# A change to a kernel

A Trainium2 kernel in raw Bass. Each change is traced through the code before it is run; then its result is given, and at the end why.

## The inputs

From the reference program:

~~~python
D_MODEL = 1024
BATCH = 1
SEQ = 128
DEPTH = 2
DEC_BATCH = 1
DEC_SEQ = 256
PAST_LEN = 128
GRID_W = 64
N_MIXERS = 2
N_CONV_LAYERS = (DEPTH + 1) // 2
N_DN_LAYERS = DEPTH // 2
D_FF = 2816
CONV_WIDTH = 31
DN_HEADS = 8
DN_DK = 128
DN_DV = 128
DN_QK = DN_HEADS * DN_DK
DN_VD = DN_HEADS * DN_DV
DN_PROJ = 2 * DN_QK + 2 * DN_VD + 4 * DN_HEADS
DN_SHORT_CONV = 3
DN_CHUNK = 64
N_MOD = 9
DEEPNORM_ALPHA = (2.0 * DEPTH) ** 0.25
DEEPNORM_BETA = (8.0 * DEPTH) ** -0.25
LN_EPS = 1e-5
kernel_name = "hybrid_conv_deltanet_flow_step"
_drawn_inputs = setup_inputs
def setup_inputs(seed: int = 0) -> dict:
    key = jax.random.key(seed)
    ks = jax.random.split(key, 32)
    f32 = jnp.float32
    nrm = lambda i, shape, s: jax.random.normal(ks[i], shape, f32) * s
    d = D_MODEL
    dt = jnp.exp(jax.random.uniform(ks[24], (N_DN_LAYERS, 2, DN_HEADS), f32, np.log(1e-3), np.log(1e-1)))
    return {
        "x_prompt": nrm(0, (BATCH, SEQ, d), 1.0),
        "x_sample": nrm(1, (DEC_BATCH, DEC_SEQ, d), 1.0),
        "state_delta": nrm(2, (DEC_BATCH, N_DN_LAYERS, 2, DN_HEADS, DN_DK, DN_DV), 0.3),
        "c": nrm(3, (DEC_BATCH, d), 1.0),
        "c_ctx": nrm(4, (d,), 1.0),
        "w_mod": nrm(5, (DEPTH, d, N_MOD * d), 0.5 * d ** -0.5),
        "b_mod": nrm(6, (DEPTH, N_MOD * d), 0.02),
        "ln_g": 1.0 + nrm(7, (DEPTH, 3, d), 0.02),
        "ln_b": nrm(8, (DEPTH, 3, d), 0.02),
        "ffn_w_in": nrm(9, (DEPTH, 2, d, 2 * D_FF), d ** -0.5),
        "ffn_w_out": nrm(10, (DEPTH, 2, D_FF, d), DEEPNORM_BETA * D_FF ** -0.5),
        "cv_w1": nrm(11, (N_CONV_LAYERS, d, 2 * d), d ** -0.5),
        "cv_b1": nrm(12, (N_CONV_LAYERS, 2 * d), 0.02),
        "cv_dw": nrm(13, (N_CONV_LAYERS, CONV_WIDTH, d), CONV_WIDTH ** -0.5),
        "cv_dwb": nrm(14, (N_CONV_LAYERS, d), 0.02),
        "cv_ln_g": 1.0 + nrm(15, (N_CONV_LAYERS, d), 0.02),
        "cv_ln_b": nrm(16, (N_CONV_LAYERS, d), 0.02),
        "cv_w2": nrm(17, (N_CONV_LAYERS, d, d), DEEPNORM_BETA * d ** -0.5),
        "cv_b2": nrm(18, (N_CONV_LAYERS, d), 0.02),
        "dn_w_in": nrm(19, (N_DN_LAYERS, d, DN_PROJ), d ** -0.5),
        "dn_conv": nrm(20, (N_DN_LAYERS, DN_SHORT_CONV, 2 * DN_QK + DN_VD), DN_SHORT_CONV ** -0.5),
        "dn_a_log": jnp.log(jax.random.uniform(ks[21], (N_DN_LAYERS, 2, DN_HEADS), f32, 1.0, 16.0)),
        "dn_dt_bias": jnp.log(jnp.expm1(dt)),
        "dn_norm_g": 1.0 + nrm(22, (N_DN_LAYERS, DN_DV), 0.02),
        "dn_w_out": nrm(23, (N_DN_LAYERS, DN_VD, d), DEEPNORM_BETA * DN_VD ** -0.5),
    }
def setup_inputs(seed=0):
    import zlib
    import numpy as np
    out = dict(_drawn_inputs(seed))
    spreads = {}
    factors = {'cv_b1': 8.0,
     'cv_dwb': 8.0,
     'cv_ln_g': 31.196,
     'cv_ln_b': 30.938,
     'cv_b2': 8.0,
     'dn_norm_g': 58.929}
    for name, (base, spread) in spreads.items():
        noise = np.random.default_rng([zlib.crc32(name.encode()), seed]).standard_normal(out[name].shape)
        drawn = base * np.exp(spread * noise) if base else spread * noise
        out[name] = __import__('jax').numpy.asarray(drawn.astype(out[name].dtype))
    for name, factor in factors.items():
        out[name] = (out[name] * factor).astype(out[name].dtype)
    return out
~~~

## The kernel

This version passes the check below. Parts that the changes do not touch are left out, as marked.

~~~python
import numpy as np
import concourse.bass as bass
from concourse import mybir
F32 = mybir.dt.float32
F32R = mybir.dt.float32r
I32 = mybir.dt.int32
ACT = mybir.ActivationFunctionType
ALU = mybir.AluOpType
ds = bass.ds
P = 128
D = 1024
KC = D // P
DEPTH = 2
DFF = 2816
FC = DFF // P
TP, TS = 128, 256
T = TP + TS
NT = T // P
GW = 64
TAPS = 31
H = 8
ALPHA = (2.0 * DEPTH) ** 0.25
LN_EPS = 1e-5
GROUPS = ((0, 0, TP), (1, TP, T))
RING = 4
DN_BLOCKS = 32
UNITS = (2 * FC + 3 * KC, 2 * KC + KC, 2 * FC + 3 * KC, 2 * FC + 3 * KC, DN_BLOCKS + KC, 2 * FC + 3 * KC)
UNIT0 = tuple(sum(UNITS[:s]) for s in range(6))
FFN_THIRDS = ((0, 8), (8, 15), (15, 22))
COL_BMOD = (0, P)
COL_LNG, COL_LNB = 72, P + 72
COL_DW = 2 * P
COL_C = 3 * P + 120
COL_DNCONV = 4 * P
COL_B1, COL_DWB, COL_CLNG, COL_CLNB, COL_B2, COL_CCTX = (4 * P + n for n in (72, 88, 96, 104, 112, 120))
MOD_FIRST = 2
MOD_BESIDE_IN = {0: 5, 2: 5}
MOD_BESIDE_OUT = {0: 2, 2: 2, 3: 2}
MOD_COLS = 32
MW = D // 4
def program(nc, x_prompt, x_sample, state_delta, c, c_ctx, w_mod, b_mod, ln_g, ln_b, ffn_w_in, ffn_w_out,
# ... lines 42 to 46 left out
    with ctx:
        def sb(name, shape, dt=F32, where=ctx):
            return where.enter_context(nc.sbuf_tensor(name, shape, dt))
        def sem(name):
            return ctx.enter_context(nc.semaphore(name))
# ... lines 52 to 69 left out
        begun = sb("begun", [P, 4])
        r_sum = sb("r_sum", [P, T])
        square = sb("square", [P, 4, T])
        k_head = sb("k_head", [P, T])
        rstd = sb("rstd", [P, T])
        with ExitStack() as region:
            mod_raw = sb("mod_raw", [P, 4, D], F32, region)
        with ExitStack() as region:
            qk_decay = sb("qk_decay", [P, 2, NT, P], F32, region)
            step_p = sb("step_p", [P, 2, NT, P], F32, region)
            v_beta = sb("v_beta", [P, 2, NT, P], F32, region)
            k_decay = sb("k_decay", [P, 2, 2, P], F32, region)
            u_sb = sb("u_sb", [P, 2, P], F32, region)
            s_old = sb("s_old", [P, 2, P], F32, region)
            s_new = sb("s_new", [P, 2, P], F32, region)
            s_out = sb("s_out", [P, 2, P], F32, region)
        sb("mod_raw_place", [P, 4, D])
        with ExitStack() as region:
            act_hi = sb("act_hi", [P, FC, T], F32R, region)
            act_lo = sb("act_lo", [P, FC, T], F32R, region)
            silu_g = sb("silu_g", [P, 2, T], F32, region)
            act_full = sb("act_full", [P, 2, T], F32, region)
        with ExitStack() as region:
            x_rows = sb("x_rows", [P, NT, D], F32, region)
            table = sb("table", [P, 5, P], F32, region)
        with ExitStack() as region:
            HALF = TAPS // 2
            GR = TS // GW
# ... lines 98 to 140 left out
        q_decay = square[:, 2:4, :]
        q_head = rstd
        inv = h_full[:, 0:2, :].rearrange("p d (t c) -> p d t c", c=P)
        inv_t = h_full[:, 2:4, :].rearrange("p d (t c) -> p d t c", c=P)
        SCAN = ((0, 1, 2), (0, 2, 1))
        LEVELS = 7
        def every_other(ap, n, side):
            if len(ap.shape) == 2:
                return ap.rearrange("p (a s c) -> p a s c", s=2, c=1 << n)[:, :, side]
            return ap.rearrange("p t (a s c) -> p t a s c", s=2, c=1 << n)[:, :, :, side]
        bank = [ctx.enter_context(nc.psum_tensor(f"bank{n}", [P, 512], F32)) for n in range(8)]
        mean_ps, var_ps = bank[4], bank[5]
        mod_ps = bank[6][:, 0:MW]
        mod_turned_ps = bank[7][:, 0:2 * P]
        consts = sem("consts")
        table_in = [sem(f"table_in{n}") for n in range(5)]
        x_in = [sem(f"x_in{n}") for n in range(NT)]
        turned = sem("turned")
        table_out = sem("table_out")
        cond_ready = sem("cond_ready")
        w_in = [sem(f"w_in{n}") for n in range(RING)]
        w_hi_ready = sem("w_hi_ready")
        w_lo_ready = sem("w_lo_ready")
        unit_used = sem("unit_used")
        mod_in = [sem(f"mod_in{n}") for n in range(4)]
        mod_used = sem("mod_used")
        mod_copied = sem("mod_copied")
# ... lines 168 to 193 left out
        state_in = sem("state_in")
# ... lines 195 to 209 left out
        sel_ready = sem("sel_ready")
        norm_spread = sem("norm_spread")
        rows_spread = sem("rows_spread")
# ... lines 213 to 228 left out
        t_joined = sem("t_joined")
        ks_ready = sem("ks_ready")
        x_set = sem("x_set")
        u_ready = sem("u_ready")
        u_copied = sem("u_copied")
        s_added = sem("s_added")
        s_stored = sem("s_stored")
        s_updated = sem("s_updated")
        o_added = sem("o_added")
# ... lines 238 to 260 left out
        def in_view(w, cols):
            return w.rearrange("(k p) (b m) -> p k b m", p=P, m=P) if cols else w
# ... lines 263 to 265 left out
        def norm_of(s):
            return s + (s > 0)
        squares_at = [square[:, n] for n in range(4)] + [h_full[:, n] for n in range(4)]
        ADDS = ((0, 1), (2, 3), (0, 2))
        DN_CONSTS = 15 + 6 * LEVELS
        GATE_A_BETA = 5
        LAST_UNIT = UNIT0[stages - 1] + UNITS[stages - 1]
        def mod_col(s):
            return 72 * (s // 3) + 24 * (s % 3)
        def ffn_of(s):
            return ffn_w_in[s // 3, (s % 3) // 2], ffn_w_out[s // 3, (s % 3) // 2]
# ... lines 277 to 280 left out
        def in_slices(q):
            return (range(0, 2), *(range(n, n + 1) for n in range(2, KC)), range(0))[q]
        def out_slices(s, q):
            return range(q, q + 1) if s in MOD_BESIDE_OUT and q < KC else range(0)
        @block.sync
        def _(sp):
            def load_unit(u, slot, src, chunks=8, first=False):
                if not first:
                    sp.wait_ge(w_hi_ready, u - RING + 1)
                    sp.wait_ge(w_lo_ready, u - RING + 1)
                sp.dma_start(w_raw[:, slot, 0:chunks], src).then_inc(w_in[slot], 16)
            def load_mod(g0, i, k, first=False):
                if not first:
                    sp.wait_ge(mod_used, KC * i + (KC * g0 + k - 3))
                src = w_mod[g0 // 9, k * P:(k + 1) * P, ds(i * D + g0 % 9 * D, D)]
                sp.dma_start(mod_raw[:, k % 4], src).then_inc(mod_in[k % 4], 16)
            def ffn_in_units(s, pair, eighth=0, beside=None, first=False, which=range(4)):
                wv = ffn_of(s)[0].rearrange("(k p) m -> p k m", p=P)
                for j in range(4):
                    col = (j % 2) * DFF + (j // 2) * P
                    if j in which:
                        load_unit(UNIT0[s] + 4 * pair + j, j, wv[:, :, ds(pair * (2 * P) + col, P)], first=first)
                    if beside is not None:
                        for k in in_slices(eighth + j):
                            load_mod(mod_in_chunk[s], beside, k)
# ... lines 306 to 405 left out
            def lower_h(k):
                for o in range(KC):
                    pool.wait_ge(h_hi_ready, KC * k + o + 1)
                    pool.tensor_tensor(h_lo[:, o], h_full[:, o % 4], h_hi[:, o].bitcast(F32), ALU.subtract).then_inc(h_lo_ready, 1)
            def sum_squares(norm):
                for j, (a, b) in enumerate(ADDS):
                    if j < 2:
                        pool.wait_ge(squared, KC * norm + 2 * j + 2)
                    else:
                        pool.wait_ge(sum_g, 3 * norm + 2)
                    pool.tensor_tensor(squares_at[a], squares_at[a], squares_at[b], ALU.add).then_inc(sum_g, 1)
# ... lines 417 to 431 left out
                def each(instruction):
                    done[0] += 1
                    instruction.then_inc(dn_consts, 1)
                    pool.wait_ge(dn_consts, done[0])
# ... lines 436 to 508 left out
        def _(act):
            def upper_w(u, slot, lap):
                if not (isinstance(u, int) and u < RING):
                    act.wait_ge(unit_used, u - RING + 1)
                act.wait_ge(w_in[slot], lap * 16)
                act.activation(w_hi[:, slot], w_raw[:, slot], ACT.Copy).then_inc(w_hi_ready, 1)
            def upper_h(k, o):
                act.wait_ge(h_ready, KC * k + o + 1)
                act.activation(h_hi[:, o], h_full[:, o % 4], ACT.Copy).then_inc(h_hi_ready, 1)
            def squares(norm, src):
                for o in range(KC):
                    act.wait_ge(centred, KC * norm + o + 1)
                    act.activation(squares_at[o], src[:, o], ACT.Square).then_inc(squared, 1)
                act.wait_ge(var_added, norm + 1)
                act.activation(rstd[:, :], var_ps[:, 0:T], ACT.Sqrt, bias=eps[:, :]).then_inc(dev_ready, 1)
            def delta_on_scalar(u0):
# ... lines 525 to 529 left out
                act.wait_ge(dn_small_in, 64)
                act.activation(w_ab_hi[:, :, :], w_ab[:, :, :], ACT.Copy).then_inc(w_ab_ready, 1)
                for b in range(H + 1):
                    if b < H:
# ... lines 534 to 539 left out
                    if b:
                        act.wait_ge(v_turned, b)
                        act.activation(v_tok[:, :, b - 1], bank[6 + (b - 1) % 2][:, 0:T].rearrange("p (t c) -> p t c", c=P),
                                       ACT.Copy).then_inc(v_stored, 1)
                for j in range(H):
                    for b in range(4 * j, 4 * j + 4) if j < 4 else ():
# ... lines 546 to 561 left out
                    if j == 2:
# ... lines 563 to 569 left out
                        act.activation(beta[:, :, :], ab[:, :, 2 * H:4 * H], ACT.Sigmoid).then_inc(gate_a, 1)
                act.activation(begun[:, 3:4], eps[:, :], ACT.Copy).then_inc(head_done, 1)
                with act.Fori(0, H) as h:
                    for d in range(2):
                        act.wait_ge(diff_ready, 2 * h + d + 1)
                        act.activation(decay[:, d], qk_decay[:, d], ACT.Exp).then_inc(decay_ready, 1)
                    for d in range(2):
                        act.activation(qk_decay[:, d], qk_decay[:, d], ACT.Exp).then_inc(decay_ready, 1)
                    for d in range(2):
                        act.activation(q_decay[:, d, TP:T], bank[2 + d][:, TP:T], ACT.Exp).then_inc(q_exp_ready, 1)
                    for n in range(1, LEVELS):
                        for d in range(2):
                            act.wait_ge(p_ready, h * (2 * LEVELS) + 2 * n + d + 1)
                            act.activation(every_other(step_p[:, d], n, d), every_other(bank[d][:, 0:T].rearrange("p (t c) -> p t c", c=P), n, d), ACT.Copy).then_inc(p_copied, 1)
                        if n < LEVELS - 1:
                            for d in range(2):
                                act.wait_ge(inv_turned, h * (2 * (LEVELS - 2)) + 2 * (n - 1) + d + 1)
                                act.activation(every_other(inv[:, d], n + 1, d),
                                               every_other(bank[2 + d][:, 0:T].rearrange("p (t c) -> p t c", c=P), n + 1, d), ACT.Copy).then_inc(inv_copied, 1)
                    for k in range(NT):
                        for d in range(2):
                            act.wait_ge(u_ready, 6 * h + 2 * k + d + 1)
                            if k:
                                act.wait_ge(o_added, 6 * h + 2 * (k - 1) + d + 1)
                            act.activation(u_sb[:, d], bank[2 + d][:, 0:P], ACT.Copy).then_inc(u_copied, 1)
                        if k == 0:
                            act.wait_ge(state_in, 16 * h + 16)
                            for d in range(2):
                                act.wait_ge(s_added, 4 * h + d + 1)
                                act.activation(s_out[:, d], bank[4 + d][:, 0:P], ACT.Copy).then_inc(s_stored, 1)
                    act.wait_ge(o_added, 6 * h + 6)
                    act.activation(o_all[:, ds(h, 1)], bank[6][:, 0:T].unsqueeze(1), ACT.Copy).then_inc(head_done, 1)
                act.wait_ge(head_done, H + 1)
                for h in range(H):
                    if h >= 4:
                        act.wait_ge(o_summed, h - 3)
                    act.activation(square[:, h % 4], o_all[:, h], ACT.Square).then_inc(o_squared, 1)
                act.wait_ge(o_summed, H)
                act.activation(qk_norm[0:H, :], bank[4][0:H, 0:T], ACT.Sqrt, scale=1.0 / P, bias=eps[0:H, :]).then_inc(o_norm_ready, 1)
                for o in range(KC):
                    act.wait_ge(o_gated, H + o + 1)
                    act.activation(h_hi[:, o], h_full[:, o % 4], ACT.Copy).then_inc(o_hi, 1)
                for o in range(KC):
                    u = u0 + DN_BLOCKS + o + RING
# ... lines 614 to 624 left out
            for s in range(stages):
                u0 = UNIT0[s]
                if is_ffn[s]:
                    f0 = FC * ffns[s]
                    with act.Fori(0, FC // 2) as i:
                        for q in range(2):
                            act.wait_ge(unit_used, u0 + 4 * i + 2 * q + 2)
                            act.activation(silu_g[:, q], bank[2 + q][:, 0:T], ACT.Silu).then_inc(silu_ready, 1)
                            act.wait_ge(act_ready, f0 + 2 * i + q + 2)
                            act.activation(act_hi[:, ds(2 * i + q, 1)], act_full[:, ds(q, 1)], ACT.Copy).then_inc(act_hi_ready, 1)
                            for j in range(2):
                                upper_w(u0 + 4 * i + 2 * q + j + RING, 2 * q + j, i + (u0 // RING + 2))
# ... lines 637 to 644 left out
                elif s == 1:
                    for o in range(KC):
# ... lines 647 to 651 left out
                        for tap in (range(16), range(16, TAPS))[o % 2]:
# ... lines 653 to 658 left out
                            else:
                                if n > 3:
                                    act.wait_ge(tap_g, n - 3)
                                act.activation(row_prod[:, n % 4], src, ACT.Copy, scale=w).then_inc(row_tap, 1)
                            if tap in (4, 12, 20, 28):
                                u = u0 + 2 * o + (tap in (12, 28)) + RING
                                upper_w(u, u % RING, u // RING + 1)
                    squares(1, conv)
                    for o in range(KC):
# ... lines 668 to 672 left out
                        act.wait_ge(conv_act, o + 1)
                        act.activation(h_hi[:, o], conv_full[:, o % 4], ACT.Copy).then_inc(conv_hi, 1)
                    for o in range(KC):
                        u = u0 + 2 * KC + o
# ... lines 677 to 694 left out
        def _(dve):
            def lower_w(u, slot):
                dve.wait_ge(w_hi_ready, u + 1)
                dve.tensor_tensor(w_lo[:, slot], w_raw[:, slot], w_hi[:, slot].bitcast(F32), ALU.subtract).then_inc(w_lo_ready, 1)
            def copy_mod(g0, i):
                dve.wait_ge(mod_used, KC * i + KC * (g0 + 1))
                dve.tensor_copy(mod_rows, mod_ps).then_inc(mod_copied, 1)
            def store_mod(g0, i):
                dve.wait_ge(mod_turned, i + g0 + 1)
                pairs = lambda ap: ap.rearrange("p (j e) c -> p j e c", e=2)
                src = mod_turned_ps.rearrange("p (e j c) -> p j e c", e=2, j=4)[:, :, :, 0:2]
                bias = params[:, ds(KC * i + (COL_BMOD[g0 // 9] + g0 % 9 * KC), KC)].unsqueeze(2).to_broadcast([P, KC, 2])
                dve.tensor_tensor(pairs(mod[:, ds(KC * i + KC * g0, KC), :]), src, pairs(bias), ALU.add).then_inc(mod_ready, 1)
            def scale_of(k):
                dve.wait_ge(mod_ready, 3 * k + 2)
                dve.tensor_scalar(scale1[:, :, :], mod[:, mod_col(k) + KC:mod_col(k) + 2 * KC, :], 1.0, None,
                                  ALU.add).then_inc(small, 1)
            def fold(s):
                scale_of(s + 1)
                dve.wait_ge(small, 2 * s + 3)
                of_norm = lambda col: params[:, col + s * KC:col + (s + 1) * KC].unsqueeze(2).to_broadcast([P, KC, 2])
                dve.tensor_tensor(h_scale[:, :, :], scale1[:, :, :], of_norm(COL_LNG), ALU.mult).then_inc(folded, 1)
                dve.tensor_tensor(h_shift[:, :, :], scale1[:, :, :], of_norm(COL_LNB), ALU.mult).then_inc(folded, 1)
                dve.wait_ge(folded, 3 * s + 2)
                dve.tensor_tensor(h_shift[:, :, :], h_shift[:, :, :], mod[:, mod_col(s + 1):mod_col(s + 1) + KC, :], ALU.add).then_inc(folded, 1)
            def modulate(k, o, src, scale, shift):
                if KC * k + o >= 4:
                    dve.wait_ge(h_lo_ready, KC * k + o - 3)
                for g, a, b in GROUPS:
                    last = dve.tensor_scalar(h_full[:, o % 4, a:b], src[:, o, a:b], scale[:, o, g:g + 1],
                                             shift[:, o, g:g + 1], ALU.mult, ALU.add)
                last.then_inc(h_ready, 1)
            def deviation(norm, src, mean_there, count, meanwhile=None):
                dve.wait_ge(mean_there, count)
                for o in range(KC):
# ... lines 730 to 760 left out
                    def add_tap(chain, out, src, tap, bias=None):
                        nonlocal taps
                        if chain not in last:
                            ops = (ALU.mult, ALU.add) if bias is not None else (ALU.mult,)
                            dve.tensor_scalar(out, src, tap_w(tap), bias, *ops).then_inc(tap_v, 1)
                        else:
                            dve.wait_ge(tap_v, last[chain])
                            dve.scalar_tensor_tensor(out, src, tap_w(tap), out, ALU.mult, ALU.add).then_inc(tap_v, 1)
                        taps += 1
                        last[chain] = taps
# ... lines 771 to 791 left out
            def delta_on_vector(u0):
# ... lines 793 to 851 left out
                dve.wait_ge(gate_v, 14)
                def select(h, ahead):
                    one = lambda rows, n: (ident[0:rows, ahead:ahead + n * H].rearrange("p (n c) -> p n c", c=H)[:, :, ds(h, 1)]
                                           .to_broadcast([rows, n, P]))
                    dve.tensor_copy(sel_qk[:, :, :], one(2 * H, 2))
                    dve.tensor_copy(sel_row[:, :, :], one(4 * H, 4)).then_inc(sel_ready, 1)
                select(0, 0)
                tiles = lambda ap: ap[:, 0:T].rearrange("p (t c) -> p t c", c=P)
                with dve.Fori(0, H) as h:
                    dve.wait_ge(norm_spread, h + 1)
                    dve.tensor_tensor(k_head[:, :].unsqueeze(1), qk[:, ds(h + H, 1)], bank[0][:, 0:T].unsqueeze(1), ALU.mult).then_inc(qk_ready, 1)
                    dve.tensor_tensor(q_head[:, :].unsqueeze(1), qk[:, ds(h, 1)], bank[1][:, 0:T].unsqueeze(1), ALU.mult).then_inc(qk_ready, 1)
                    dve.wait_ge(rows_spread, h + 1)
                    for d in range(2):
                        for t in range(NT):
                            last = dve.scalar_tensor_tensor(qk_decay[:, d, t], bank[2 + d][:, t * P:(t + 1) * P], g_col[:, t, ds(h + d * H, 1)],
                                                            never[:, d], ALU.subtract, ALU.add)
                        last.then_inc(diff_ready, 1)
                    dve.wait_ge(kk_ready, h + 1)
                    for d in range(2):
                        dve.wait_ge(decay_ready, 4 * h + d + 1)
                        dve.scalar_tensor_tensor(decay[:, d], decay[:, d], -1.0, tiles(bank[6]), ALU.mult, ALU.mult).then_inc(a_step, 1)
                    for d in range(2):
                        dve.wait_ge(a_step, 4 * h + d + 1)
                        dve.tensor_tensor(decay[:, d], decay[:, d], tiles(bank[4 + d]), ALU.mult).then_inc(a_step, 1)
                    for n in range(LEVELS):
                        for d in range(2):
# ... lines 879 to 881 left out
                            if n == 0:
                                dve.wait_ge(inv_begun, h + 1)
                                dve.wait_ge(a_step, 4 * h + 2 + d + 1)
                                dve.wait_ge(p_ready, h * (2 * LEVELS) + d + 1)
                                dve.memset(carrier[:, 2 * n + d:2 * n + d + 1], 0.0)
                                dve.copy_predicated(inv_there, there, every_other(decay[:, d], n, 1 - d))
                                dve.copy_predicated(inv_here, here, every_other(tiles(bank[d]), n, d)).then_inc(t_joined, 1)
                            else:
                                dve.wait_ge(t_ready, h * (2 * (LEVELS - 1)) + 2 * (n - 1) + d + 1)
                                dve.memset(carrier[:, 2 * n + d:2 * n + d + 1], 0.0)
                                last = dve.copy_predicated(inv_there, there, every_other(tiles(bank[4 + d]), n, 1 - d))
                                last.then_inc(t_joined, 1)
                        if n == 1:
                            dve.wait_ge(k_turned, h + 1)
# ... lines 896 to 901 left out
                        if n == 2:
# ... lines 903 to 905 left out
                            for d in range(2):
                                dve.wait_ge(q_exp_ready, 2 * h + d + 1)
                                dve.tensor_tensor(q_decay[:, d, TP:T], q_decay[:, d, TP:T], q_head[:, TP:T], ALU.mult).then_inc(q_decay_ready, 1)
                        if n == 3:
                            select(h, 1)
                    dve.wait_ge(v_beta_ready, h + 1)
                    for k in (1, 2):
                        for d in range(2):
                            t = SCAN[d][k]
                            dve.wait_ge(ks_ready, 4 * h + 2 * (k - 1) + d + 1)
                            dve.scalar_tensor_tensor(v_beta[:, d, t], bank[d][:, 0:P], minus_beta_g[:, t, ds(h + d * H, 1)],
                                                     v_beta[:, d, t], ALU.mult, ALU.add).then_inc(x_set, 1)
                        if k == 1:
                            for d in range(2):
                                dve.wait_ge(s_added, 4 * h + 2 + d + 1)
                                dve.scalar_tensor_tensor(s_new[:, d], s_old[:, d], tot_decay[:, SCAN[d][1], ds(h + d * H, 1)],
                                                         bank[4 + d][:, 0:P], ALU.mult, ALU.add).then_inc(s_updated, 1)
                dve.wait_ge(head_done, H + 1)
                for h in range(H):
# ... lines 925 to 953 left out
            for s in range(stages):
# ... lines 955 to 957 left out
                    def in_pair(pair, beside=None):
                        for q in range(2):
                            if q and beside is not None:
                                copy_mod(mod_in_chunk[s], beside)
                            dve.wait_ge(silu_ready, f0 + 2 * pair + q + 1)
                            dve.tensor_tensor(act_full[:, q], silu_g[:, q], bank[q][:, 0:T], ALU.mult).then_inc(act_ready, 1)
                            dve.wait_ge(act_hi_ready, f0 + 2 * pair + q + 1)
                            dve.tensor_tensor(act_lo[:, ds(2 * pair + q, 1)], act_full[:, ds(q, 1)],
                                              act_hi[:, ds(2 * pair + q, 1)].bitcast(F32), ALU.subtract).then_inc(act_lo_ready, 1)
                            for j in range(2):
                                lower_w(u0 + 4 * pair + 2 * q + j + RING, 2 * q + j)
# ... lines 969 to 983 left out
                dve.tensor_scalar(gate[:, :, :], mod[:, mod_col(s) + 2 * KC:mod_col(s) + 3 * KC, :],
                                  0.5 if is_ffn[s] else 1.0, None, ALU.mult).then_inc(small, 1)
                dve.wait_ge(small, 2 * s + 2)
                dve.wait_ge(r_scaled, s + 1)
                def add_gated(done, count, o, ps):
                    dve.wait_ge(done, count)
                    for g, a, b in GROUPS:
                        last = dve.scalar_tensor_tensor(r[:, ds(o, 1), a:b], ps[:, a:b].unsqueeze(1), gate[:, ds(o, 1), g:g + 1],
                                                        r[:, ds(o, 1), a:b], ALU.mult, ALU.add)
                    last.then_inc(r_ready, 1)
                if is_ffn[s]:
                    v0 = u0 + 2 * FC
                    def out_body(i, units):
                        for q in range(12):
                            if q % 3 == 2:
                                add_gated(unit_used, v0 + 12 * i + q + 1, 4 * i + q // 3, bank[(q // 3) % 2])
                            if q < units:
                                lower_w(v0 + 12 * i + q + RING, q % RING)
                            if s in MOD_BESIDE_OUT and q == KC:
                                copy_mod(mod_out_chunk[s], i)
                            if s in MOD_BESIDE_OUT and q == KC + 2:
                                store_mod(mod_out_chunk[s], i)
# ... lines 1006 to 1025 left out
                def normalise(o):
                    dve.tensor_tensor(r[:, o], r[:, o], rstd[:, :], ALU.mult).then_inc(normed, 1)
# ... lines 1028 to 1041 left out
        def _(pe):
            def split_product(ps, w_slot, k, a_hi, a_lo, start, stop):
                pe.matmul(ps, w_hi[:, w_slot, k], a_hi, start=start, stop=False)
                pe.matmul(ps, w_hi[:, w_slot, k], a_lo, start=False, stop=False)
                return pe.matmul(ps, w_lo[:, w_slot, k], a_hi, start=False, stop=stop)
            def unit(u, slot, ps, hi, lo, chunks, first=True, last=True):
                pe.wait_ge(w_lo_ready, u + 1)
                for n, k in enumerate(chunks):
                    mm = split_product(ps, slot, n, hi[:, k], lo[:, k], first and n == 0, last and n == len(chunks) - 1)
                mm.then_inc(unit_used, 1)
            def units_of_input(u, slots, ready, count):
                pe.wait_ge(w_lo_ready, u + 2)
                for k in range(KC):
                    pe.wait_ge(ready, count + k + 1)
                    for slot, ps in slots:
                        mm = split_product(ps[:, 0:T], slot, k, h_hi[:, k], h_lo[:, k], k == 0, k == KC - 1)
                        if k == KC - 1:
                            mm.then_inc(unit_used, 1)
            def variance(norm):
                for j, done in enumerate((sum_g, sum_v)):
                    pe.wait_ge(done, 3 * norm + 3)
                    mm = pe.matmul(var_ps[:, 0:T], mean_w[:, :], squares_at[4 * j], start=(j == 0), stop=(j == 1))
                mm.then_inc(var_added, 1)
            def mod_slice(g0, i, k):
                if k == 0 and not (isinstance(i, int) and g0 + i == 0):
                    pe.wait_ge(mod_copied, i + g0)
                pe.wait_ge(mod_in[k % 4], i * 32 + (32 * g0 + 16 * (k // 4 + 1)))
                for j in range(4):
                    mm = pe.matmul(mod_ps[MOD_COLS * j:MOD_COLS * (j + 1), :], cond[:, k, :], mod_raw[:, k % 4, MW * j:MW * (j + 1)],
                                   start=(k == 0), stop=(k == KC - 1))
                mm.then_inc(mod_used, 1)
            def turn_mod(g0, i):
                if not (isinstance(i, int) and g0 + i == 0):
                    pe.wait_ge(mod_ready, i + g0)
                pe.wait_ge(mod_copied, i + g0 + 1)
                for e in range(2):
                    mm = pe.transpose(mod_turned_ps[:, e * P:(e + 1) * P], mod_rows[:, e * P:(e + 1) * P], ident[:, :])
                mm.then_inc(mod_turned, 1)
            def delta_on_tensor(u0):
# ... lines 1081 to 1101 left out
                for j in range(H):
# ... lines 1103 to 1125 left out
                    if j == 6:
# ... lines 1127 to 1129 left out
                        for d in range(2):
                            pe.matmul(cols[:, :, d * H:(d + 1) * H], tri[:, d], log_a[:, :, d * H:(d + 1) * H], start=True, stop=True)
                        pe.matmul(bank[6][:, 0:6 * H], ones[:, :], log_a[:, :, :].rearrange("p t c -> p (t c)"), start=True, stop=True).then_inc(gate_t, 1)
                        pe.wait_ge(silu_done, 3 * H + 5)
                        pe.wait_ge(gate_v, 8)
# ... lines 1135 to 1137 left out
                        mm.then_inc(gate_t, 1)
                pe.wait_ge(gate_v, 13)
                pe.wait_ge(qk_norm_ready, 4)
                def spread(ps, sel, hi, lo):
                    pe.matmul(ps[:, 0:T], sel, hi, start=True, stop=False)
                    return pe.matmul(ps[:, 0:T], sel, lo, start=False, stop=True)
                def spread_norms():
                    spread(bank[0], sel_qk[:, 1], qk_rnorm_hi[:, :], qk_rnorm_lo[:, :])
                    spread(bank[1], sel_qk[:, 0], qk_rnorm_hi[:, :], qk_rnorm_lo[:, :]).then_inc(norm_spread, 1)
                def spread_rows():
                    for n in range(4):
                        mm = spread(bank[2 + n], sel_row[:, n], rows_hi[:, :], rows_lo[:, :])
                    mm.then_inc(rows_spread, 1)
                pe.wait_ge(sel_ready, 1)
                pe.wait_ge(silu_done, 4 * H)
                spread_norms()
                spread_rows()
                with pe.Fori(0, H) as h:
                    pe.wait_ge(qk_ready, 2 * h + 2)
                    pe.wait_ge(head_done, h + 1)
                    for ps, m in ((bank[6], k_head), (bank[7], q_head)):
                        for t in range(NT):
                            mm = pe.matmul(ps[:, t * P:(t + 1) * P], k_head[:, t * P:(t + 1) * P], m[:, t * P:(t + 1) * P], start=True, stop=True)
                    mm.then_inc(kk_ready, 1)
                    pe.wait_ge(inv_begun, h + 1)
                    for n in range(LEVELS):
                        for d in range(2):
                            if n == 0:
                                pe.wait_ge(a_step, 4 * h + 2 + d + 1)
                            elif n == 1:
                                pe.wait_ge(t_joined, h * (2 * LEVELS) + d + 1)
                            else:
                                pe.wait_ge(inv_copied, h * (2 * (LEVELS - 2)) + 2 * (n - 2) + d + 1)
                            for t in range(NT):
                                if n == 0:
# ... lines 1173 to 1180 left out
                        if n:
                            for d in range(2):
                                pe.wait_ge(p_copied, h * (2 * (LEVELS - 1)) + 2 * (n - 1) + d + 1)
                                for t in range(NT):
                                    mm = pe.matmul(bank[4 + d][:, t * P:(t + 1) * P], step_p[:, d, t], inv_t[:, d, t], start=True, stop=True)
                                mm.then_inc(t_ready, 1)
                        if 0 < n < LEVELS - 1:
                            for d in range(2):
                                pe.wait_ge(t_joined, h * (2 * LEVELS) + 2 * n + d + 1)
                                if n == 1:
                                    pe.wait_ge(q_exp_ready, 2 * h + d + 1)
                                for t in range(NT):
                                    mm = pe.transpose(bank[2 + d][:, t * P:(t + 1) * P], inv_t[:, d, t], ident[:, :])
                                mm.then_inc(inv_turned, 1)
                    pe.wait_ge(v_beta_ready, h + 1)
                    pe.wait_ge(k_decay_ready, h + 1)
                    pe.wait_ge(q_decay_ready, 2 * h + 2)
                    for k in range(NT):
                        for d in range(2):
                            t = SCAN[d][k]
                            if k == 0:
                                pe.wait_ge(t_joined, (h + 1) * (2 * LEVELS) - 1 + d)
                            else:
                                pe.wait_ge(x_set, 4 * h + 2 * (k - 1) + d + 1)
                            pe.matmul(bank[2 + d][:, 0:P], inv_t[:, d, t], v_beta[:, d, t], start=True, stop=True).then_inc(u_ready, 1)
                        if k == NT - 1:
                            pe.wait_ge(sel_ready, h + 2)
                            spread_norms()
                        if k == 0:
                            pe.wait_ge(state_in, 16 * h + 16)
                            for d in range(2):
                                t = SCAN[d][1]
                                pe.matmul(bank[d][:, 0:P], k_head[:, t * P:(t + 1) * P], s_old[:, d], start=True, stop=True).then_inc(ks_ready, 1)
                        for d in range(2):
                            t = SCAN[d][k]
                            pe.wait_ge(u_copied, 6 * h + 2 * k + d + 1)
                            if k < 2:
                                if k:
                                    pe.wait_ge(s_stored, 2 * h + d + 1)
                                pe.matmul(bank[4 + d][:, 0:P], k_decay[:, d, k], u_sb[:, d], start=True, stop=True).then_inc(s_added, 1)
                            out = bank[6][:, t * P:(t + 1) * P]
                            if k:
                                pe.matmul(out, (s_old, s_new)[k - 1][:, d], q_decay[:, d, t * P:(t + 1) * P],
                                          start=False, stop=False, skip_group_check=True)
                            pe.matmul(out, u_sb[:, d], qk_decay[:, d, t], start=(k == 0 and d == 0), stop=False,
                                      skip_group_check=True).then_inc(o_added, 1)
                        if k == 1:
                            for d in range(2):
                                t = SCAN[d][2]
                                pe.wait_ge(s_updated, 2 * h + d + 1)
                                pe.matmul(bank[d][:, 0:P], k_head[:, t * P:(t + 1) * P], s_new[:, d], start=True, stop=True).then_inc(ks_ready, 1)
                    spread_rows()
                for h in range(H):
                    pe.wait_ge(o_squared, h + 1)
                    pe.matmul(bank[4][0:H, 0:T], one_hot[:, 2 * H - 1 - h:3 * H - 1 - h], square[:, h % 4],
                              start=(h == 0), stop=(h == H - 1)).then_inc(o_summed, 1)
                pe.wait_ge(o_rnorm_ready, 1)
                for h in range(H):
                    if h >= 2:
                        pe.wait_ge(o_gated, H + h - 1)
                    pe.matmul(bank[h % 2][:, 0:T], ident[0:H, h:h + 1].to_broadcast([H, P]), qk_norm[0:H, :],
                              start=True, stop=True).then_inc(o_spread, 1)
                units_of_input(u0 + DN_BLOCKS, ((0, bank[2]), (1, bank[3])), o_lo, 0)
                for o in range(2, KC):
# ... lines 1245 to 1267 left out
            for s in range(stages):
# ... lines 1269 to 1271 left out
                    def in_pair(pair, eighth=0, beside=None):
                        for q in range(2):
                            for j, ps in ((2 * q, bank[q]), (2 * q + 1, bank[2 + q])):
                                if j == 0:
                                    units_of_input(u0 + 4 * pair, ((0, bank[0]), (1, bank[2])), h_lo_ready, KC * s)
                                elif j >= 2:
                                    unit(u0 + 4 * pair + j, j, ps[:, 0:T], h_hi, h_lo, range(KC))
                                if beside is not None:
                                    for k in in_slices(eighth + j):
                                        mod_slice(mod_in_chunk[s], beside, k)
                            pe.wait_ge(act_ready, f0 + 2 * pair + q + 1)
# ... lines 1283 to 1332 left out
                pe.wait_ge(r_ready, KC * (s + 1) + 1)
                pe.matmul(mean_ps[:, 0:T], mean_w[:, :], r[:, KC - 1], start=False, stop=True).then_inc(mean_ready, 1)
                variance(norm_of(s))
            pe.wait_ge(x_ready, KC * (stages + 1))
# ... lines 1337 to 1344 left out
_INS = ['x_prompt', 'x_sample', 'state_delta', 'c', 'c_ctx', 'w_mod', 'b_mod', 'ln_g', 'ln_b', 'ffn_w_in', 'ffn_w_out',
        'cv_w1', 'cv_b1', 'cv_dw', 'cv_dwb', 'cv_ln_g', 'cv_ln_b', 'cv_w2', 'cv_b2',
        'dn_w_in', 'dn_conv', 'dn_a_log', 'dn_dt_bias', 'dn_norm_g', 'dn_w_out']
_OUTS = [(1, TP, D), (1, TS, D), (1, 1, 2, H, P, P)]
def kernel(**inputs):
# ... lines 1350 to 1353 left out
    for name in _INS:
        a = np.ascontiguousarray(inputs[name])
        arrays["in_" + name] = a
        args.append(nc.dram_tensor("in_" + name, a.shape, mybir.dt.from_np(a.dtype), kind="ExternalInput").ap())
    for i, shape in enumerate(_OUTS):
        args.append(nc.dram_tensor(f"out_{i}", shape, F32, kind="ExternalOutput").ap())
# ... lines 1360 to 1363 left out
~~~

## The check

Each version is built for the chip and then run in the instruction-level simulator with its race detector on. The run must end, and the outputs must be finite and agree with the reference within bounds. A version can fail by a data race, a semaphore race, a deadlock, NaN or inf, wrong values, a read of memory that it has not written, or a refusal by the build. The simulator fills memory that was never written with NaN and refuses most reads of bytes that still belong to an earlier tile. The race detector takes semaphore waits and drains, with what follows from them, as order. Queue order serves between TensorE's matmuls and transposes, except in the row-tile case below; on another engine it does not order a compute instruction's write after an earlier compute instruction's read, whatever the distance. It also counts as data races, when nothing orders them, two engines on one PSUM bank and 32-partition quadrant, reads included; two matmuls from different row tiles of one tiling mode into one bank and quadrant; and two Pool instructions in which different Q7 cores both read or both write the same 16 partitions, the cores being counted from each operand's start partition. A wait on an engine's compute instruction covers its earlier compute instructions. Most reads of SBUF or PSUM bytes last written under another tensor's name are refused, padding included.

## Change 1, to the kernel above

~~~diff
--- before.py
+++ after.py
@@ -79,7 +79,7 @@
             step_p = sb("step_p", [P, 2, NT, P], F32, region)
             v_beta = sb("v_beta", [P, 2, NT, P], F32, region)
             k_decay = sb("k_decay", [P, 2, 2, P], F32, region)
-            u_sb = sb("u_sb", [P, 2, P], F32, region)
+            u_sb = sb("u_sb", [P, 2, 2, P], F32, region)
             s_old = sb("s_old", [P, 2, P], F32, region)
             s_new = sb("s_new", [P, 2, P], F32, region)
             s_out = sb("s_out", [P, 2, P], F32, region)
@@ -152,6 +152,8 @@
         mean_ps, var_ps = bank[4], bank[5]
         mod_ps = bank[6][:, 0:MW]
         mod_turned_ps = bank[7][:, 0:2 * P]
+        def u_bank(k, d):
+            return bank[2 + d] if k != 1 else bank[d]
         consts = sem("consts")
         table_in = [sem(f"table_in{n}") for n in range(5)]
         x_in = [sem(f"x_in{n}") for n in range(NT)]
@@ -589,10 +591,10 @@
                     for k in range(NT):
                         for d in range(2):
                             act.wait_ge(u_ready, 6 * h + 2 * k + d + 1)
-                            if k:
-                                act.wait_ge(o_added, 6 * h + 2 * (k - 1) + d + 1)
-                            act.activation(u_sb[:, d], bank[2 + d][:, 0:P], ACT.Copy).then_inc(u_copied, 1)
-                        if k == 0:
+                            if k == 2:
+                                act.wait_ge(o_added, 6 * h + d + 1)
+                            act.activation(u_sb[:, k % 2, d], u_bank(k, d)[:, 0:P], ACT.Copy).then_inc(u_copied, 1)
+                        if k == 1:
                             act.wait_ge(state_in, 16 * h + 16)
                             for d in range(2):
                                 act.wait_ge(s_added, 4 * h + d + 1)
@@ -861,7 +863,7 @@
                     dve.wait_ge(norm_spread, h + 1)
                     dve.tensor_tensor(k_head[:, :].unsqueeze(1), qk[:, ds(h + H, 1)], bank[0][:, 0:T].unsqueeze(1), ALU.mult).then_inc(qk_ready, 1)
                     dve.tensor_tensor(q_head[:, :].unsqueeze(1), qk[:, ds(h, 1)], bank[1][:, 0:T].unsqueeze(1), ALU.mult).then_inc(qk_ready, 1)
-                    dve.wait_ge(rows_spread, h + 1)
+                    dve.wait_ge(rows_spread, 2 * h + 1)
                     for d in range(2):
                         for t in range(NT):
                             last = dve.scalar_tensor_tensor(qk_decay[:, d, t], bank[2 + d][:, t * P:(t + 1) * P], g_col[:, t, ds(h + d * H, 1)],
@@ -1147,7 +1149,8 @@
                 def spread_rows():
                     for n in range(4):
                         mm = spread(bank[2 + n], sel_row[:, n], rows_hi[:, :], rows_lo[:, :])
-                    mm.then_inc(rows_spread, 1)
+                        if n % 2:
+                            mm.then_inc(rows_spread, 1)
                 pe.wait_ge(sel_ready, 1)
                 pe.wait_ge(silu_done, 4 * H)
                 spread_norms()
@@ -1195,40 +1198,42 @@
                     pe.wait_ge(v_beta_ready, h + 1)
                     pe.wait_ge(k_decay_ready, h + 1)
                     pe.wait_ge(q_decay_ready, 2 * h + 2)
-                    for k in range(NT):
+                    pe.wait_ge(state_in, 16 * h + 16)
+                    for d in range(2):
+                        t = SCAN[d][1]
+                        pe.matmul(bank[d][:, 0:P], k_head[:, t * P:(t + 1) * P], s_old[:, d], start=True, stop=True).then_inc(ks_ready, 1)
+                    def solve(k, ready, count):
                         for d in range(2):
-                            t = SCAN[d][k]
-                            if k == 0:
-                                pe.wait_ge(t_joined, (h + 1) * (2 * LEVELS) - 1 + d)
-                            else:
-                                pe.wait_ge(x_set, 4 * h + 2 * (k - 1) + d + 1)
-                            pe.matmul(bank[2 + d][:, 0:P], inv_t[:, d, t], v_beta[:, d, t], start=True, stop=True).then_inc(u_ready, 1)
-                        if k == NT - 1:
-                            pe.wait_ge(sel_ready, h + 2)
-                            spread_norms()
-                        if k == 0:
-                            pe.wait_ge(state_in, 16 * h + 16)
-                            for d in range(2):
-                                t = SCAN[d][1]
-                                pe.matmul(bank[d][:, 0:P], k_head[:, t * P:(t + 1) * P], s_old[:, d], start=True, stop=True).then_inc(ks_ready, 1)
+                            pe.wait_ge(ready, count + d)
+                            pe.matmul(u_bank(k, d)[:, 0:P], inv_t[:, d, SCAN[d][k]], v_beta[:, d, SCAN[d][k]],
+                                      start=True, stop=True).then_inc(u_ready, 1)
+                    def outputs(k, d):
+                        t = SCAN[d][k]
+                        pe.wait_ge(u_copied, 6 * h + 2 * k + d + 1)
+                        if k < 2:
+                            if k:
+                                pe.wait_ge(s_stored, 2 * h + d + 1)
+                            pe.matmul(bank[4 + d][:, 0:P], k_decay[:, d, k], u_sb[:, k % 2, d], start=True, stop=True).then_inc(s_added, 1)
+                        out = bank[6][:, t * P:(t + 1) * P]
+                        if k:
+                            pe.matmul(out, (s_old, s_new)[k - 1][:, d], q_decay[:, d, t * P:(t + 1) * P],
+                                      start=False, stop=False, skip_group_check=True)
+                        pe.matmul(out, u_sb[:, k % 2, d], qk_decay[:, d, t], start=(k == 0 and d == 0), stop=False,
+                                  skip_group_check=True).then_inc(o_added, 1)
+                    solve(0, t_joined, (h + 1) * (2 * LEVELS) - 1)
+                    solve(1, x_set, 4 * h + 1)
+                    for k in range(2):
                         for d in range(2):
-                            t = SCAN[d][k]
-                            pe.wait_ge(u_copied, 6 * h + 2 * k + d + 1)
-                            if k < 2:
-                                if k:
-                                    pe.wait_ge(s_stored, 2 * h + d + 1)
-                                pe.matmul(bank[4 + d][:, 0:P], k_decay[:, d, k], u_sb[:, d], start=True, stop=True).then_inc(s_added, 1)
-                            out = bank[6][:, t * P:(t + 1) * P]
-                            if k:
-                                pe.matmul(out, (s_old, s_new)[k - 1][:, d], q_decay[:, d, t * P:(t + 1) * P],
-                                          start=False, stop=False, skip_group_check=True)
-                            pe.matmul(out, u_sb[:, d], qk_decay[:, d, t], start=(k == 0 and d == 0), stop=False,
-                                      skip_group_check=True).then_inc(o_added, 1)
-                        if k == 1:
-                            for d in range(2):
-                                t = SCAN[d][2]
-                                pe.wait_ge(s_updated, 2 * h + d + 1)
-                                pe.matmul(bank[d][:, 0:P], k_head[:, t * P:(t + 1) * P], s_new[:, d], start=True, stop=True).then_inc(ks_ready, 1)
+                            outputs(k, d)
+                    for d in range(2):
+                        t = SCAN[d][2]
+                        pe.wait_ge(s_updated, 2 * h + d + 1)
+                        pe.matmul(bank[d][:, 0:P], k_head[:, t * P:(t + 1) * P], s_new[:, d], start=True, stop=True).then_inc(ks_ready, 1)
+                    solve(2, x_set, 4 * h + 3)
+                    pe.wait_ge(sel_ready, h + 2)
+                    spread_norms()
+                    for d in range(2):
+                        outputs(2, d)
                     spread_rows()
                 for h in range(H):
                     pe.wait_ge(o_squared, h + 1)
~~~

### Trace

1. Hunks in order.
 - `u_sb` grows from [P,2,P] to [P,2,2,P] in the overlay region under `mod_raw_place`.
 - `u_bank(k, d)` is new: bank 2+d for k=0 and 2, bank d for k=1.
 - ACT: the `o_added` wait remains only at k=2, the copy reads `u_bank` and writes slot k%2, and the `s_out` copies move from k==0 to k==1.
 - DVE: the `rows_spread` wait becomes 2h+1.
 - PE: `spread_rows` increments at n=1 and n=3.
 - PE scan: the `state_in` wait and first `ks` products move ahead of the solves. Order is then solve 0, solve 1, outputs 0, outputs 1, second `ks`, solve 2, `spread_norms`, outputs 2, `spread_rows`.

2. Does the region still fit? Bytes per partition: `qk_decay`, `step_p`, `v_beta` 3072 each = 9216; `k_decay` 2048 gives 11264; `u_sb` now 2048 gives 13312; `s_old`, `s_new`, `s_out` 1024 each give 16384. `mod_raw_place` is [P,4,D] F32 = 4·1024·4 = 16384. The fit is exact, so nothing spills into `act_hi`.

3. Do the shifted tensors meet old `mod_raw` traffic differently? `s_old` moves from byte 12288 to 13312, both inside mod slot 3 (12288 to 16383). `s_out` now ends in the last KiB of the same slot. Printed mod work runs beside stages 0, 2 and 3, and delta is stage 4. The ACT writes follow `u_ready` and `s_added` from PE, whose earlier mod matmuls are covered. The DMA into `s_old` overlays the same slot as before; its guard is in left-out lines.

4. `rows_spread` values: the initial spread gives 1 and 2; the one at the end of h=0 gives 3 and 4; at the end of h=6, 15 and 16. DVE waits 1, 3, ..., 15, each meaning that banks 2 and 3 are written. The reads following are `bank[2 + d]` only. Banks 4 and 5 are first read in the second `a_step` round, after `dve.wait_ge(kk_ready, h + 1)`; the `kk_ready` matmul follows `spread_rows` on PE, so it covers n=2 and 3. DVE reading bank 2 while PE writes bank 4 is no bank collision. The overwrite of `qk_decay` is still behind outputs 2, which precede n=1 in PE order. Any other waiter on `rows_spread` would be in left-out lines.

5. Is bank d free for the hoisted `ks`? Its last contents are level-6 `step_p` products. ACT reads them for `p_copied`, and PE at n=6 waits `h*12 + 10 + d + 1`, i.e. 11 and 12 at h=0, before the `t_ready` matmuls. DVE read bank d only at n=0, covered by the `t_joined` wait at n=1. `k_head` was waited through `qk_ready`, and `s_old` through `state_in`. The banks are free.

6. Solve 0 writes bank 2+d after `t_joined` 14h+13+d. At h=0 these are 13 and 14, the last level's joins. The inverse transposes in bank 2+d were drained by `inv_copied` 10h+9+d, waited at n=6.

7. Solve 1 waits `x_set` 4h+1+d, after DVE has read bank d and updated `v_beta[:, d, t]`. It then overwrites bank d. DVE's update may now run beside solve 0, but solve 0 reads tile 0 while DVE writes tile 1 (d=0) or tile 2 (d=1). These are disjoint SBUF bytes.

8. Can the second `ks` hit bank d while ACT still reads u for k=1? `outputs(1, d)` waits `u_copied` 6h+3 and 6h+4 for both directions before those matmuls. The next DVE read of bank d follows `ks_ready` 4h+3+d, which also places it after ACT's read. No overlap remains.

9. Solve 2 waits `x_set` 4h+3+d and writes bank 2+d, whose u for k=0 was copied before `outputs(0, d)`. `spread_norms` writes banks 0 and 1 after both `x_set` values 4h+3 and 4h+4. `spread_rows` writes banks 2 and 3 after `u_copied` 6h+5 and 6h+6; banks 4 and 5 were drained by `s_stored` and `s_updated`.

10. `u_sb` slots: k=0 writes slot 0, k=1 slot 1, k=2 slot 0. The k=2 write waits `o_added` 6h+d+1; outputs run (0,0), (0,1), so values 6h+1 and 6h+2 are exactly the readers of slot 0. Across heads, `act.wait_ge(o_added, 6 * h + 6)` covers every read of both slots. The dropped wait at k=1 guarded a slot no longer shared.

11. Is there a cycle? ACT at k=1 waits `u_ready` 6h+3, needing solve 1, needing `x_set` 4h+1, needing only the hoisted `ks` and `v_beta_ready`. PE's outputs 0 need `u_copied` 6h+1 and 6h+2, which ACT gives at k=0 without `o_added`. ACT then waits `s_added` 4h+1 and 4h+2 from outputs 0, and stores. PE's outputs 1 wait `s_stored` 2h+1 and 2h+2. DVE takes `s_added` 4h+3 and 4h+4, gives `s_updated`, and PE proceeds. ACT k=2 waits `u_ready` 6h+5 from solve 2, already after `o_added` 6h+2. The chain runs through.

12. The earlier `state_in` wait could stall only if the load of head h waited on solve 0 of that same head; the SP lines are left out, and printed lines show no such need. `s_out` reuse keeps its `state_in` wait ahead of the ACT write.

13. Bank 6 accumulation: the order stays (0,0), (0,1), (1,0), (1,1), (2,0), (2,1), with `start` on the first only. The Trainium skill's PSUM page says `first_mm` clears the whole bank's bits in the written quadrants, so tiles 1 and 2 are overwritten on first touch and then added to. Numbers per increment of `o_added`, `u_ready`, `s_added` and `ks_ready` are unchanged. `s_new` is rewritten next head after `kk_ready`, beyond outputs 2.

14. Legality: `u_sb[:, k % 2, d]` is a [P,P] F32 SBUF operand as before; `u_bank` yields PSUM for TensorE output and ScalarE input, both allowed. Each new slot is fully written by ACT before PE reads it.

15. No printed line yields a fault. The riskiest new access is solve 1's u in bank d, between DVE's read and the second `ks`; it is closed by `x_set` before and `u_copied` 6h+2k+d+1 after. What remains is an unseen guard on SP or Pool. The forecast is a pass.

Verdict before the run: it passes the check (chance of passing: 88 in 100).

### Result

The version passed the check.

## Why change 1 passed

A near version failed with a data race:

~~~text
PsumBankConflict: PSUM bank conflict (core 0): PE WRITE(bank2) and the earlier Activation READ(bank2) both use PSUM bank 2, partitions 0-31, and nothing orders them: the earlier instruction is Activation instruction #767 and engine PE is only synchronized with Activation instructions through #766.
Prior Instruction I-3771 : ACT Activation wait:S[u_ready]>=R[Activation_tmp_3768] out=[dt.float32@u_sb_set:[[512, 128], [1, 128]]] in=[dt.float32@bank2_set:[[512, 128], [1, 128]], 0, 1, 0] func=ActivationFunctionType.Copy  update:S[u_copied]++1
[cut]
~~~

From that version to this one:

~~~diff
--- before.py
+++ after.py
@@ -153,4 +153,6 @@
         mod_ps = bank[6][:, 0:MW]
         mod_turned_ps = bank[7][:, 0:2 * P]
+        def u_bank(k, d):
+            return bank[2 + d] if k != 1 else bank[d]
         consts = sem("consts")
         table_in = [sem(f"table_in{n}") for n in range(5)]
@@ -592,5 +594,5 @@
                             if k == 2:
                                 act.wait_ge(o_added, 6 * h + d + 1)
-                            act.activation(u_sb[:, k % 2, d], bank[2 + d][:, k % 2 * P:(k % 2 + 1) * P], ACT.Copy).then_inc(u_copied, 1)
+                            act.activation(u_sb[:, k % 2, d], u_bank(k, d)[:, 0:P], ACT.Copy).then_inc(u_copied, 1)
                         if k == 1:
                             act.wait_ge(state_in, 16 * h + 16)
@@ -1204,5 +1206,5 @@
                         for d in range(2):
                             pe.wait_ge(ready, count + d)
-                            pe.matmul(bank[2 + d][:, k % 2 * P:(k % 2 + 1) * P], inv_t[:, d, SCAN[d][k]], v_beta[:, d, SCAN[d][k]],
+                            pe.matmul(u_bank(k, d)[:, 0:P], inv_t[:, d, SCAN[d][k]], v_beta[:, d, SCAN[d][k]],
                                       start=True, stop=True).then_inc(u_ready, 1)
                     def outputs(k, d):
~~~

The easiest break is where PE writes the second u. `solve(1, ...)` now follows `solve(0, ...)` with no `u_copied` wait between them; PE waits only for `x_set`, a DVE increment. That says nothing about ACT's copy of the first u out of `bank[2 + d]`.

`return bank[2 + d] if k != 1 else bank[d]` keeps this right. Bank d was last read by DVE's `v_beta` update, the instruction that raises `x_set`. ACT's copy of the second u is waited by `outputs(1, d)` before the next `ks` products reuse bank d, and `outputs(0, d)` waits for the first copy before `solve(2, ...)` returns to `bank[2 + d]`.

The near version put the second u in columns P to 2P of `bank[2 + d]`. Its message shows PE writing bank2 against ACT #767, a copy from bank2 into `u_sb`, with PE synchronized only through #766; likely the k=0, d=0 copy against the k=1 write. Different columns do not help. The rule, in the check's text and the Trainium skill's PSUM page, goes by bank and 32-partition quadrant. By that page the overlap would also be a collision on the chip; not run there.

The trace in hindsight. The forecast was right. Steps 7 to 9 decided it: `x_set` frees bank d for the second u, and `u_copied` frees bank d and `bank[2 + d]` afterwards. Step 15 named the same access as the riskiest.

Step 5 is false in "DVE read bank d only at n=0": DVE also reads `bank[0]` and `bank[1]` for `k_head` and `q_head` at the head's start, closed by `qk_ready` 2h+2. Its finding stands.

The exact fit of 16384 bytes in step 2 recounts correctly. Steps 3, 4 and 12 leaned partly on left-out lines; the pass settles their doubts about the `s_old` guard, other `rows_spread` waiters and the earlier `state_in` wait for the simulator.

To carry over. When a TensorE product is issued ahead of the wait for another engine's copy, check that its output bank and quadrant has no reader left that only the moved wait covered; separate columns of the same bank are not enough.
